# A change to a kernel

A Trainium2 kernel in Tile. Each change is traced through the code before it is run; then its result is given, and at the end why.

## The inputs

From the reference program:

~~~python
D_MODEL = 2048
BATCH = 1
SEQ = 512
DEPTH = 1
MEM_LEN = 256
HEAD_DIM = 64
A_WIDTH = 3 * D_MODEL // 8
A_HEADS = A_WIDTH // HEAD_DIM
A_PATTERNS = ((128, 1), (512, 4), (2048, 16))
B_WIDTH = D_MODEL // 4
B_HEADS = B_WIDTH // HEAD_DIM
BLOCK_Q = 128
C_HEADS = 4
C_VW = 3 * D_MODEL // 8
C_DV = C_VW // C_HEADS
C_DK = C_DV // 2
C_KW = C_HEADS * C_DK
C_GATE_RANK = 16
C_GATE_TAU = 16.0
C_CHUNK = 64
MIX_WIDTH = A_WIDTH + B_WIDTH + C_VW
PROJ_SPLITS = (A_WIDTH, A_WIDTH, A_WIDTH, B_WIDTH, B_WIDTH, B_WIDTH, B_HEADS, C_KW, C_KW, C_VW, C_VW, C_GATE_RANK)
PROJ_WIDTH = sum(PROJ_SPLITS)
CROSS_HEADS = 4
CROSS_DH = 128
CROSS_WIDTH = CROSS_HEADS * CROSS_DH
D_FF = ((8 * D_MODEL // 3 + 127) // 128) * 128
CONV_W = 3
REL_BUCKETS = 32
REL_MAX_DIST = 2048
EPS = 1e-6
kernel_name = 'hybrid_dilated_fox_gla_block'
_drawn_inputs = setup_inputs
def setup_inputs(seed: int = 0) -> dict:
    key = jax.random.key(seed)
    ks = jax.random.split(key, 21)
    def nrm(k, shape, scale):
        return jax.random.normal(k, shape, jnp.float32) * scale
    def gain(k, shape):
        return 1.0 + 0.05 * jax.random.normal(k, shape, jnp.float32)
    return {
        'x': nrm(ks[0], (BATCH, SEQ, D_MODEL), 1.0),
        'mem': nrm(ks[1], (BATCH, MEM_LEN, D_MODEL), 1.0),
        'rel_table': nrm(ks[2], (REL_BUCKETS, A_HEADS), 0.5),
        'mem_norm': gain(ks[3], (D_MODEL,)),
        'norm_final': gain(ks[4], (D_MODEL,)),
        'norm_mix': gain(ks[5], (DEPTH, D_MODEL)),
        'w_in': nrm(ks[6], (DEPTH, D_MODEL, PROJ_WIDTH), D_MODEL ** -0.5),
        'f_bias': 3.0 + nrm(ks[7], (DEPTH, B_HEADS), 0.1),
        'c_gate_w2': nrm(ks[8], (DEPTH, C_GATE_RANK, C_KW), C_GATE_RANK ** -0.5),
        'c_gate_b': nrm(ks[9], (DEPTH, C_KW), 0.1),
        'c_norm': gain(ks[10], (DEPTH, C_DV)),
        'w_out': nrm(ks[11], (DEPTH, MIX_WIDTH, D_MODEL), MIX_WIDTH ** -0.5),
        'norm_cross': gain(ks[12], (DEPTH, D_MODEL)),
        'w_cq': nrm(ks[13], (DEPTH, D_MODEL, CROSS_WIDTH), D_MODEL ** -0.5),
        'w_ckv': nrm(ks[14], (DEPTH, D_MODEL, 2 * CROSS_WIDTH), D_MODEL ** -0.5),
        'w_co': nrm(ks[15], (DEPTH, CROSS_WIDTH, D_MODEL), CROSS_WIDTH ** -0.5),
        'norm_ffn': gain(ks[16], (DEPTH, D_MODEL)),
        'w_up': nrm(ks[17], (DEPTH, D_MODEL, 2 * D_FF), D_MODEL ** -0.5),
        'conv_w': nrm(ks[18], (DEPTH, CONV_W, D_FF), CONV_W ** -0.5),
        'conv_b': nrm(ks[19], (DEPTH, D_FF), 0.02),
        'w_down': nrm(ks[20], (DEPTH, D_FF, D_MODEL), D_FF ** -0.5),
    }
def setup_inputs(seed=0):
    import zlib
    import numpy as np
    out = dict(_drawn_inputs(seed))
    spreads = {}
    factors = {'mem_norm': 7.73,
     'f_bias': 54.48,
     'c_gate_b': 3.45,
     'c_norm': 2.95,
     'norm_cross': 8.0,
     'conv_b': 36.901,
     'norm_ffn': 8.0}
    for name, (base, spread) in spreads.items():
        noise = np.random.default_rng([zlib.crc32(name.encode()), seed]).standard_normal(out[name].shape)
        drawn = base * np.exp(spread * noise) if base else spread * noise
        out[name] = __import__('jax').numpy.asarray(drawn.astype(out[name].dtype))
    for name, factor in factors.items():
        out[name] = (out[name] * factor).astype(out[name].dtype)
    return out
~~~

## The kernel

This version passes the check below. Parts that the changes do not touch are left out, as marked.

~~~python
import math
from collections import deque
from contextlib import ExitStack
import numpy as np
import concourse.bacc as bacc
import concourse.bass as bass
import concourse.tile as tile
from concourse import mybir
from concourse.bass_utils import run_bass_kernel_spmd
F32 = mybir.dt.float32
F32R = mybir.dt.float32r
I32 = mybir.dt.int32
AF = mybir.ActivationFunctionType
ALU = mybir.AluOpType
AX = mybir.AxisListType
P = 128
D = 2048
KT = D // P
S = 512
NT = S // P
MEM = 256
MT = MEM // P
EPS = 1e-6
DH = 64
A_HEADS = 12
B_HEADS = 8
A_PAIRS = A_HEADS // 2
B_PAIRS = B_HEADS // 2
C_HEADS = 4
C_DK = 96
C_DV = 192
RANK = 16
TAU = 16.0
X_HEADS = 4
X_DH = 128
D_FF = 5504
FT = D_FF // P
FB = 4
LEVELS = (64, 32, 16, 8, 4, 2, 1)
A_PATTERNS = ((128, 1), (512, 4), (2048, 16))
REL_BUCKETS = 32
REL_MAX_DIST = 2048
NEG = -1e30
WR = 3
WS = 4
QB = 2
PB = 1
SB = 2
G0 = 3 * P + B_HEADS + RANK
GX = 640
O_QA, O_KA, O_VA = 0, 768, 1536
O_QB, O_KB, O_VB = 2304, 2816, 3328
O_F = 3840
O_QC, O_KC, O_VC, O_RC, O_GL = 3848, 4232, 4616, 5384, 6152
MIX_ORDER = list(range(10, 16)) + list(range(0, 10))
def _units_out(w, cols):
    k, n = w.shape[0] // P, len(cols) // P
    a = w[:, cols].reshape(k // 8, 8, P, n, P)
    return a.transpose(3, 0, 2, 1, 4).reshape(n * (k // 8), P, 8 * P)
def _units_nat(w, cols):
    a = w[:, cols].reshape(KT // 2, 2, P, len(cols))
    return a.transpose(0, 2, 1, 3).reshape(KT // 2, P, 2 * len(cols))
def _units_wide(w, k0, kn):
    a = w[k0 * P:(k0 + kn) * P].reshape(kn, P, 8, 2, P)
    return a.transpose(2, 1, 3, 0, 4).reshape(8, P, kn * 256)
def _t5_bucket(dist):
    max_exact = REL_BUCKETS // 2
    d = np.maximum(dist, 1).astype(np.float32)
    large = max_exact + (np.log(d / max_exact) / math.log(REL_MAX_DIST / max_exact)
                         * (REL_BUCKETS - max_exact)).astype(np.int32)
    return np.where(dist < max_exact, dist, np.minimum(large, REL_BUCKETS - 1)).astype(np.int32)
def _constants():
# ... lines 73 to 81 left out
    lnm[ok] = np.log(count[ok].astype(np.float64)).astype(f)
    lnm = np.repeat(lnm[None], A_HEADS, 0)
    tri = np.where(np.arange(P)[None, :] <= np.arange(P)[:, None], 0.0, NEG).astype(f)
    lmask = np.zeros((P, len(LEVELS) * 64 + P), np.int32)
# ... lines 86 to 108 left out
    def heads_c(o):
        return np.concatenate([np.concatenate([r(o + 96 * h, o + 96 * (h + 1)),
                                               r(o + 288 + 32 * h, o + 288 + 32 * (h + 1))]) for h in range(3)])
# ... lines 112 to 144 left out
def _view(t, off, dims):
    return bass.AP(t.tensor, t.offset + off, [list(t.ap[0])] + [list(d) for d in dims])
class _Trunk:
    def __init__(self, tc, es, d, out):
        self.tc, self.es, self.nc, self.d, self.out = tc, es, tc.nc, d, out
        nc = tc.nc
        self.con = es.enter_context(tc.tile_pool(name="con", bufs=1))
        self.wp = es.enter_context(tc.tile_pool(name="wp", bufs=1))
        self.xp = es.enter_context(tc.tile_pool(name="xp", bufs=1))
        self.mc = es.enter_context(tc.tile_pool(name="mc", bufs=1))
        self.ps = es.enter_context(tc.tile_pool(name="ps", bufs=1, space=bass.MemoryType.PSUM))
        self.dr = es.enter_context(tc.tile_pool(name="dr", bufs=1, space=bass.MemoryType.DRAM))
        self.bg = deque()
        nc.scalar.preload_act_table_set("natural_log_exp_and_others")
        con = self.con
        self.gains = con.tile([P, 5 * KT], F32, name="gains")
        nc.scalar.dma_start(out=self.gains, in_=d["gains"])
        self.ident = con.tile([P, P], F32, name="ident")
        nc.scalar.dma_start(out=self.ident, in_=d["c_ident"])
        self.ones = con.tile([P, P], F32, name="ones")
        nc.gpsimd.memset(self.ones, 1.0)
        self.mhalf = con.tile([P, 16], F32, name="mhalf")
        nc.gpsimd.memset(self.mhalf, -0.5)
        self.conv = con.tile([P, 4 * FT], F32, name="conv")
        self.tri = con.tile([P, P], F32, name="tri")
    def pool(self, es, name, side):
        return es.enter_context(self.tc.tile_pool(name=name, bufs=1, side=side, reuse_waits="tile"))
    def stream(self, k):
        pool = self.mc if k < 6 else self.mab
        return pool.tile([P, S], F32, name="str", tag="str", bufs=6 if k < 6 else 10)
    def weave(self, n):
        while n > 0 and self.bg:
            try:
                next(self.bg[0])
                n -= 1
            except StopIteration:
                self.bg.popleft()
    def flush(self):
        self.weave(1 << 30)
    def acc(self):
        return self.ps.tile([P, S], F32, name="acc", tag="acc", bufs=4)
    def pst(self, tag):
        return self.ps.tile([P, S], F32, name="ps" + tag, tag="att", bufs=4)
    def gain(self, i, k):
        return self.gains[:, i * KT + k:i * KT + k + 1]
    def xslot(self, n=S):
        hi = self.xp.tile([P, n], F32R, name="xhi", tag="xhi", bufs=KT, padded_shape=[P, S])
        lo = self.xp.tile([P, n], F32R, name="xlo", tag="xlo", bufs=KT, padded_shape=[P, S])
        return hi, lo
    def split(self, src, n=S):
        nc = self.nc
        hi, lo = self.xslot(n)
        nc.scalar.activation(hi, src, AF.Copy)
        nc.vector.tensor_tensor(lo, src, hi.bitcast(F32), op=ALU.subtract)
        return hi, lo
    def split_gain(self, src, g, n=S):
        nc = self.nc
        hi, lo = self.xslot(n)
        nc.scalar.activation(hi, src, AF.Copy, scale=g)
        nc.vector.scalar_tensor_tensor(lo, src, g, hi.bitcast(F32), op0=ALU.mult, op1=ALU.subtract)
        return hi, lo
    def weights(self, src, pieces=1, keep=False):
        nc = self.nc
        n = src.shape[-1]
        raw = self.wp.tile([P, n], F32, name="wraw", tag="wraw", bufs=WR, padded_shape=[P, 1024])
# ... lines 210 to 212 left out
        parts = []
        for i in range(2):
# ... lines 215 to 217 left out
            else:
                hi = self.wp.tile([P, n // 2], F32R, name="whi", tag="whi", bufs=WS, padded_shape=[P, 512])
                lo = self.wp.tile([P, n // 2], F32R, name="wlo", tag="wlo", bufs=WS, padded_shape=[P, 512])
# ... lines 221 to 223 left out
        def get(off, w):
            h, o = divmod(off, n // 2)
            return parts[h][0][:, o:o + w], parts[h][1][:, o:o + w]
        return get
    def mm3(self, out, lh, ll, rh, rl, start, stop):
        nc = self.nc
        nc.tensor.matmul(out, lh, rh, start=start, stop=False)
        nc.tensor.matmul(out, lh, rl, start=False, stop=False)
        nc.tensor.matmul(out, ll, rh, start=False, stop=stop)
    def out_units(self, src, nt, xs, evac, n=S):
        box = {}
        halves = len(xs) // 8
        def unit(half):
            if half == 0:
                box["ps"] = self.acc()
            w = self.weights(src[nt * halves + half])
            for kk in range(8):
                k = half * 8 + kk
                wh, wl = w(kk * P, P)
                self.mm3(box["ps"][:, :n], wh, wl, xs[k][0], xs[k][1], k == 0, k == len(xs) - 1)
            if half == halves - 1:
                evac(box["ps"])
        return [lambda h=h: unit(h) for h in range(halves)]
    def nat_units(self, src, u0, xs, tiles, evac, pieces=False):
        box = {}
        def unit(u):
            if u == 0:
                box["ps"] = [self.acc() for _ in range(tiles)]
            w = self.weights(src[u0 + u], 2 if pieces and u == 0 else 1)
            n = src.shape[-1] // 2
            for t in range(tiles):
                for kk in range(2):
                    k = 2 * u + kk
                    wh, wl = w(kk * n, n)
                    tt = slice(t * P, (t + 1) * P)
                    xh, xl = xs(k)
                    o = box["ps"][t][:, :n]
                    self.nc.tensor.matmul(o, xh[:, tt], wh, start=(k == 0), stop=False)
                    self.nc.tensor.matmul(o, xh[:, tt], wl, start=False, stop=False)
                    self.nc.tensor.matmul(o, xl[:, tt], wh, start=False, stop=(k == KT - 1))
                if u == KT // 2 - 1:
                    evac(t, box["ps"][t])
        return [lambda u=u: unit(u) for u in range(KT // 2)]
    def run(self, units, n=0):
        for u in units:
            u()
            self.weave(n)
    def stats(self, parts, n, name, pool=None):
        nc = self.nc
        tl = n // P
        ss = self.pst("T")
        for t in range(tl):
            for i, a in enumerate(parts):
                nc.tensor.matmul(ss[:, t:t + 1], a[:, t * P:(t + 1) * P], self.ones[:, 0:1],
                                 start=(i == 0), stop=(i == len(parts) - 1))
        rs = self.con.tile([P, tl], F32, name="rs" + name)
        nc.vector.tensor_scalar(rs, ss[:, :tl], 1.0 / D, EPS, op0=ALU.mult, op1=ALU.add)
        nc.gpsimd.tensor_tensor(rs, rs, self.mhalf[:, :tl], op=ALU.pow)
        bc = self.pst("T")
        for t in range(tl):
            dg = self.con.tile([P, P], F32, name="diag", tag="diag", bufs=2)
            nc.vector.tensor_scalar(dg, self.ident, rs[:, t:t + 1], None, op0=ALU.mult)
            nc.tensor.matmul(bc[:, t * P:(t + 1) * P], self.ones, dg, start=True, stop=True)
        big = (pool or self.con).tile([P, n], F32, name="R", tag="R", bufs=1)
        nc.scalar.activation(big, bc[:, :n], AF.Copy)
        return rs, big
    def pretile(self, shape, i):
        return self.pre.tile(shape, F32, name="ls%d" % i, tag="ls%d" % i, bufs=1, padded_shape=[shape[0], GX])
    def neg_log_sigmoid(self, z, shape):
        nc = self.nc
        p = shape[0]
        def t(i):
            return self.pretile(shape, i)
        mn, e, u, w = t(0), t(1), t(2), t(3)
        nc.vector.tensor_scalar(mn, z, 0.0, None, op0=ALU.min)
        nc.vector.scalar_tensor_tensor(e, mn, 2.0, z, op0=ALU.mult, op1=ALU.subtract)
        nc.scalar.activation(e, e, AF.Exp)
        nc.vector.tensor_scalar(u, e, 1.0, None, op0=ALU.add)
        nc.vector.scalar_tensor_tensor(w, u, 1.0, e, op0=ALU.subtract, op1=ALU.subtract)
        nc.scalar.activation(u, u, AF.Ln)
        nc.vector.tensor_tensor(w, w, mn, op=ALU.add)
        nc.vector.tensor_tensor(u, u, w, op=ALU.subtract)
        return u
    def attend(self, qf, kf, e, vv, bias, mix):
# ... lines 308 to 310 left out
        qs = ab.tile([P, S], F32R, name="qs", tag="qs", bufs=SB)
        kh = ab.tile([P, S], F32R, name="kh", tag="kh", bufs=SB)
        kl = ab.tile([P, S], F32R, name="kl", tag="kl", bufs=SB)
        nc.scalar.activation(qs[a], qf[a], AF.Copy)
        nc.scalar.activation(kh[a], kf[a], AF.Copy)
        nc.scalar.activation(kh[o], kf[a], AF.Copy)
        nc.vector.tensor_tensor(qs[o], qf[a], qs[a].bitcast(F32), op=ALU.subtract)
        nc.vector.tensor_tensor(kl[a], kf[a], kh[a].bitcast(F32), op=ALU.subtract)
        yield
        pth = ab.tile([P, 1664], F32R, name="pth", tag="pth", bufs=PB)
        ptl = ab.tile([P, 1664], F32R, name="ptl", tag="ptl", bufs=PB)
        nm = ab.tile([P, NT], F32, name="nm", tag="nm", bufs=3)
        sm = ab.tile([P, NT], F32, name="sm", tag="sm", bufs=3)
        pts = {}
        def scores(t):
            n = P * (t + 1)
            sc = self.pst("S")
            tt = slice(t * P, n)
            nc.tensor.matmul(sc[:, :n], qs[:, tt], kh[:, :n], start=True, stop=False)
            nc.tensor.matmul(sc[:, :n], qs[a, tt], kl[a, :n], start=False, stop=True)
            pt = pts[t] = ab.tile([P, n], F32, name="pt", tag="pt", bufs=4, padded_shape=[P, S])
            nc.vector.tensor_tensor_reduce(pt, sc[:, :n], bias(t), -1.0, 1e38, ALU.add, ALU.min, nm[:, t:t + 1])
            nc.scalar.activation(pt, pt, AF.Exp, scale=-1.0, bias=nm[:, t:t + 1], accum_out=sm[:, t:t + 1])
            nc.vector.reciprocal(sm[:, t:t + 1], sm[:, t:t + 1])
            nc.vector.tensor_scalar(pt, pt, sm[:, t:t + 1], None, op0=ALU.mult)
        def turn(t):
            n, pt = P * (t + 1), pts[t]
            tp = self.pst("T")
            for b in range(t + 1):
                nc.tensor.transpose(tp[:, b * P:(b + 1) * P], pt[:, b * P:(b + 1) * P], self.ident)
            hv = _view(pth, t * P, [[384, t + 1], [1, P]])
            lv = _view(ptl, t * P, [[384, t + 1], [1, P]])
            tv = tp[:, :n].rearrange("p (b c) -> p b c", c=P)
            nc.scalar.activation(hv, tv, AF.Copy)
            nc.vector.tensor_tensor(lv, tv, hv.bitcast(F32), op=ALU.subtract)
# ... lines 346 to 354 left out
        tmp = ab.tile([P, S], F32, name="ot", tag="pt", bufs=4)
# ... lines 356 to 358 left out
    def bias_a(self, h):
        nc = self.nc
        m = self.ab.tile([P, S], F32, name="ba", tag="ba", bufs=2)
        src = bass.AP(self.skew.tensor, self.skew.offset + h * P * GX + P - 1, [[GX - 1, P], [1, S]])
        nc.scalar.dma_start(out=m, in_=src)
        return lambda t: m[:, 384 - P * t:]
    def bias_b(self, h):
        nc = self.nc
        cb = self.ab.tile([P, S], F32, name="ba", tag="ba", bufs=2)
        nc.scalar.dma_start(out=cb, in_=bass.AP(self.cdr.tensor, self.cdr.offset + h * S, [[0, P], [1, S]]))
        def get(t):
            b = self.ab.tile([P, P * (t + 1)], F32, name="bb", tag="pt", bufs=4, padded_shape=[P, S])
            ci = self.cnat[:, t, h:h + 1]
            if t:
                nc.vector.tensor_scalar(b[:, :P * t], cb[:, :P * t], ci, None, op0=ALU.subtract)
            nc.vector.scalar_tensor_tensor(b[:, P * t:], cb[:, P * t:P * (t + 1)], ci, self.tri,
                                           op0=ALU.subtract, op1=ALU.add)
            return b
        return get
    def pair(self, qf, kf, vv, bias, h0, mix):
        for e in range(2):
            yield from self.attend(qf, kf, e, vv, bias(h0 + e), mix)
    def qk_units(self, src, p, group, xs):
        box = {}
        def evac_q(ps):
            box["q"] = self.ab.tile([P, S], F32, name="qf", tag="qf", bufs=QB)
            self.nc.vector.scalar_tensor_tensor(box["q"], ps, DH ** -0.5, self.R, op0=ALU.mult, op1=ALU.mult)
        def evac_k(ps):
            box["k"] = self.ab.tile([P, S], F32, name="kf", tag="kf", bufs=QB)
            self.nc.vector.tensor_tensor(box["k"], ps, self.R, op=ALU.mult)
            mi = p if group == "a" else A_PAIRS + p
            self.mix[mi] = self.stream(6)
            self.bg.append(self.pair(box["q"], box["k"], self.vv[group][p],
                                     self.bias_a if group == "a" else self.bias_b, 2 * p, self.mix[mi]))
        return self.out_units(src, 2 * p, xs, evac_q) + self.out_units(src, 2 * p + 1, xs, evac_k)
    def evac_v(self, t, ps, group, p0, pn):
        nc = self.nc
        for i in range(pn):
            if t == 0:
                self.vv[group][p0 + i] = self.vvp.tile([P, NT, 2 * P], F32R, name="vv", tag="vv", bufs=6)
            vv = self.vv[group][p0 + i]
            src = ps[:, i * P:(i + 1) * P].rearrange("p (e c) -> p e c", c=DH)
            base = vv[:, t, 0:1]
            hi = _view(base, 0, [[192, 2], [1, DH]])
            lo = _view(base, DH, [[DH, 2], [1, DH]])
            rs = self.rs[:, t:t + 1]
            nc.scalar.activation(hi, src, AF.Copy, scale=rs)
            nc.vector.scalar_tensor_tensor(lo, src, rs, hi.bitcast(F32), op0=ALU.mult, op1=ALU.subtract)
    def gates(self):
        nc, gl = self.nc, self.pre
        d = self.d
        w2 = gl.tile([RANK, C_HEADS * C_DK], F32, name="w2")
        nc.scalar.dma_start(out=w2, in_=d["c_w2"])
        gb = gl.tile([C_DK, C_HEADS], F32, name="gb")
        nc.scalar.dma_start(out=gb, in_=d["c_gb"])
        sm = gl.tile([C_DK, S], F32, name="smask")
# ... lines 415 to 418 left out
        glT = gl.tile([RANK, S], F32, name="glT")
        nc.vector.tensor_copy(glT, tp[:RANK, :])
        yield
        for h in range(C_HEADS):
            z = self.pst("O")
            nc.tensor.matmul(z[:C_DK, :], w2[:, h * C_DK:(h + 1) * C_DK], glT, start=True, stop=True)
            zs = gl.tile([C_DK, S], F32, name="zs", tag="zs", bufs=1)
# ... lines 426 to 430 left out
    def forget(self):
        nc, gl = self.nc, self.pre
        fb = self.con.tile([B_HEADS, 1], F32, name="fb")
# ... lines 434 to 437 left out
        z = gl.tile([B_HEADS, S], F32, name="fz", tag="zs", bufs=1)
        nc.vector.tensor_scalar(z, tp[:B_HEADS, :], fb, None, op0=ALU.add)
        n = self.neg_log_sigmoid(z, [B_HEADS, S])
        one = gl.tile([B_HEADS, S], F32, name="fone", tag="zs", bufs=1)
        nc.gpsimd.memset(one, 1.0)
        cn = gl.tile([B_HEADS, S], F32, name="cn")
        nc.vector.tensor_tensor_scan(cn, one, n, 0.0, ALU.mult, ALU.add)
        self.cdr = self.dr.tile([B_HEADS, S], F32, name="cdr")
# ... lines 446 to 451 left out
        self.cnat = self.con.tile([P, NT, B_HEADS], F32, name="cnat")
        nc.vector.tensor_copy(self.cnat, tq[:, :NT * B_HEADS].rearrange("p (t h) -> p t h", h=B_HEADS))
        yield
    def rel_bias(self):
        nc, gl = self.nc, self.pre
        oh = self.pretile([REL_BUCKETS, GX], 0)
        nc.scalar.dma_start(out=oh, in_=self.d["c_onehot"])
        ln = self.pretile([A_HEADS, GX], 1)
        nc.scalar.dma_start(out=ln, in_=self.d["c_lnm"])
        tb = gl.tile([REL_BUCKETS, A_HEADS], F32, name="tb")
        nc.scalar.dma_start(out=tb, in_=self.d["rel_table"])
        gr = self.pretile([A_HEADS, GX], 2)
        for c, n in ((0, 512), (512, 128)):
            g = self.pst("O")
            nc.tensor.matmul(g[:A_HEADS, :n], tb, oh[:, c:c + n], start=True, stop=True)
            nc.vector.tensor_tensor(gr[:, c:c + n], g[:A_HEADS, :n], ln[:, c:c + n], op=ALU.add)
        self.grev = self.dr.tile([A_HEADS, GX], F32, name="grev")
        nc.scalar.dma_start(out=self.grev, in_=gr)
        self.skew = self.dr.tile([A_HEADS, P, GX], F32, name="skew")
        nc.scalar.dma_start(out=self.skew, in_=bass.AP(self.grev.tensor, self.grev.offset,
                                                       [[GX, A_HEADS], [0, P], [1, GX]]))
        yield
    def gla(self):
        nc, gl = self.nc, self.core
        lm = gl.tile([P, len(LEVELS) * 64 + P], I32, name="lmask")
        nc.scalar.dma_start(out=lm, in_=self.d["c_lmask"])
        nrm = gl.tile([P, 6], F32, name="cnrm")
        nc.scalar.dma_start(out=nrm, in_=self.d["c_nrm"])
        on = [self.gv[:, c, :] for c in range(NT)]
        ss = gl.tile([P, NT, C_HEADS], F32, name="oss")
        def w(name, shape=(C_DK, S), bufs=1):
            return gl.tile(list(shape), F32, name=name, tag=name, bufs=bufs)
        ke = gl.tile([C_DK, S], F32, name="ke")
        nc.gpsimd.memset(ke, 0.0)
        for h in range(C_HEADS):
            q, k, b = self.gq[h], self.gk[h], self.gb[h]
            at = w("at", (P, NT, P), 1)
            nc.gpsimd.memset(at, 0.0)
            for li, s in enumerate(LEVELS):
                def cut(a, half):
                    return a.rearrange("p (n f s) -> p n f s", f=2, s=s)[:, :, half, :]
                nb = S // (2 * s)
                ref = cut(b, 0)[:, :, s - 1:s]
                refb = ref.broadcast_to([C_DK, nb, s]) if s > 1 else ref
                e = w("e", (C_DK, 2, S // 2), 2)
                e0 = e[:, 0, :].rearrange("p (n s) -> p n s", s=s)
                e1 = e[:, 1, :].rearrange("p (n s) -> p n s", s=s)
                qe = w("qe", (C_DK, S // 2), 2)
                nc.vector.tensor_tensor(e0, refb, cut(b, 1), op=ALU.subtract)
                if s > 1:
                    nc.vector.tensor_tensor(e1, cut(b, 0), refb, op=ALU.subtract)
                    nc.scalar.activation(e, e, AF.Exp, scale=1.0 / TAU)
                    nc.gpsimd.tensor_tensor(cut(ke, 0), cut(k, 0), e1, op=ALU.mult)
                    kk = ke
                else:
                    nc.scalar.activation(e[:, 0, :], e[:, 0, :], AF.Exp, scale=1.0 / TAU)
                    kk = k
                nc.gpsimd.tensor_tensor(qe.rearrange("p (n s) -> p n s", s=s), cut(q, 1), e0, op=ALU.mult)
                yield
                sc = self.pst("S")
                for c in range(NT):
                    nc.tensor.matmul(sc[:, c * 64:(c + 1) * 64], kk[:, c * P:(c + 1) * P],
                                     qe[:, c * 64:(c + 1) * 64], start=True, stop=True)
                av = at.rearrange("p c (n f s) -> p c n f s", f=2, s=s)[:, :, :, 1, :]
                mv = lm[:, li * 64:(li + 1) * 64].rearrange("p (n s) -> p n s", s=s)
# ... lines 517 to 519 left out
                yield
            sc = self.pst("S")
            for c in range(NT):
                cc = slice(c * P, (c + 1) * P)
                nc.tensor.matmul(sc[:, cc], k[:, cc], q[:, cc], start=True, stop=True)
            mv = lm[:, len(LEVELS) * 64:].unsqueeze(1).broadcast_to([P, NT, P])
            nc.vector.copy_predicated(at, mv, sc.rearrange("p (c i) -> p c i", c=NT))
            eb = w("eb")
            nc.scalar.activation(eb, b, AF.Exp, scale=-1.0 / TAU)
            qb = w("qb")
            nc.gpsimd.tensor_tensor(qb, q, eb, op=ALU.mult)
            kx = w("kx", (C_DK, 3, P))
            b4 = b.rearrange("p (c i) -> p c i", c=NT)
            nc.vector.tensor_tensor(kx, b4[:, 0:3, :], b4[:, 0:3, P - 1:P].broadcast_to([C_DK, 3, P]),
                                    op=ALU.subtract)
            last = nc.scalar.activation(kx, kx, AF.Exp, scale=1.0 / TAU)
            nc.gpsimd.tensor_tensor(kx, kx, k.rearrange("p (c i) -> p c i", c=NT)[:, 0:3, :], op=ALU.mult)
            yield
            tp = self.pst("T")
            for c in range(3):
                nc.tensor.transpose(tp[:, c * C_DK:(c + 1) * C_DK], kx[:, c, :], self.ident[:C_DK, :C_DK])
            kn = w("kn", (P, 3 * C_DK))
            nc.scalar.activation(kn, tp[:, :3 * C_DK], AF.Copy)
            yield
            hv = slice(h * C_DV, (h + 1) * C_DV)
            st = None
            for c in range(NT):
                cc = slice(c * P, (c + 1) * P)
# ... lines 548 to 569 left out
        for c in range(NT):
            for h in range(C_HEADS):
                hv = slice(h * C_DV, (h + 1) * C_DV)
                nc.vector.tensor_scalar(on[c][:, hv], on[c][:, hv], ss[:, c, h:h + 1], None, op0=ALU.mult)
            yield
        with self.tc.issue_after(last.ins):
# ... lines 576 to 578 left out
        for m in range(6):
            mx = self.mix[10 + m]
            tp = self.pst("T")
            for c in range(NT):
                nc.tensor.transpose(tp[:, c * P:(c + 1) * P], on[c][:, m * P:(m + 1) * P], self.ident)
            nc.vector.scalar_tensor_tensor(mx, tp, nrm[:, m:m + 1], mx, op0=ALU.mult, op1=ALU.mult)
            yield
    def mixer(self):
# ... lines 587 to 590 left out
        es_pre, es_core = ExitStack(), ExitStack()
        self.vvp = self.pool(es_vv, "vvp", "right")
        gl = self.pool(es_gl, "gl", "right")
        self.pre = self.pool(es_pre, "pre", "right")
        self.fg = gl.tile([P, NT, B_HEADS + RANK], F32, name="fg")
        self.gq, self.gk, self.gb = [], [], []
        for h in range(C_HEADS):
            for g, n in ((self.gq, "gq"), (self.gk, "gk"), (self.gb, "gb")):
                g.append(gl.tile([C_DK, S], F32, name=n + str(h)))
        self.gv = gl.tile([P, NT, C_HEADS * C_DV], F32, name="gv")
        xs = {}
        parts = [self.pretile([P, S], i) for i in range(2)]
        def xtile(k):
            if k not in xs:
                raw = self.raw_tile(d["xT"], k, S, k == 0)
                xs[k] = self.split_gain(raw, self.gain(0, k))
                self.square(k, raw, parts, lambda n: self.pretile([P, n], 2 + k % 2))
                if k == KT - 1:
                    self.rs, self.R = self.stats(parts, S, "x")
            return xs[k]
        def evac_first(t, ps):
            self.evac_v(t, ps, "a", 0, 3)
            nc.scalar.activation(self.fg[:, t, :], ps[:, 384:G0], AF.Copy, scale=self.rs[:, t:t + 1])
        self.run(self.nat_units(d["w_first"], 0, xtile, NT, evac_first, True))
        nc.scalar.dma_start(out=self.tri, in_=d["c_tri"])
        nc.scalar.dma_start(out=self.conv, in_=d["conv"])
        xl = [xs[k] for k in range(KT)]
        def evac_c(dst, scale, j):
            def f(ps):
                for rows, o, h in ((96, 0, j), (32, 96, 3)):
                    src = ps[o:o + rows]
                    dv = dst[h] if h < 3 else dst[3][32 * j:32 * j + 32]
                    r = self.R[o:o + rows]
                    if scale is None:
                        nc.vector.tensor_tensor(dv, src, r, op=ALU.mult)
                    else:
                        nc.vector.scalar_tensor_tensor(dv, src, scale, r, op0=ALU.mult, op1=ALU.mult)
            return f
        self.bg.append(self.gates())
        self.bg.append(self.forget())
        self.bg.append(self.rel_bias())
        for j in range(6):
            self.run(self.out_units(d["w_qkc"], j, xl,
                                    evac_c(self.gq if j < 3 else self.gk, C_DK ** -0.5 if j < 3 else None, j % 3)), 2)
        for i in range(2):
            def evac_vc(t, ps, i=i):
                nc.scalar.activation(self.gv[:, t, 384 * i:384 * (i + 1)], ps[:, :384], AF.Copy,
                                     scale=self.rs[:, t:t + 1])
            self.run(self.nat_units(d["w_vc"], 8 * i, lambda k: xl[k], NT, evac_vc), 1)
        self.flush()
        es_pre.close()
        self.core = self.pool(es_core, "core", "right")
        self.bg.append(self.gla())
        for m in range(6):
            def evac_r(ps, m=m):
                self.mix[10 + m] = self.stream(0)
                nc.vector.tensor_tensor(self.mix[10 + m], ps, self.R, op=ALU.mult)
            self.run(self.out_units(d["w_rc"], m, xl, evac_r), 5)
        self.run(self.nat_units(d["w_va"], 0, lambda k: xl[k], NT, lambda t, ps: self.evac_v(t, ps, "a", 3, 3)), 4)
        self.flush()
        es_core.close()
        es_gl.close()
        self.mab = self.pool(self.es, "mab", "left")
        self.ab = self.pool(es_ab, "ab", "right")
        for p in range(A_PAIRS):
            self.run(self.qk_units(d["w_qka"], p, "a", xl), 5)
        self.run(self.nat_units(d["w_vb"], 0, lambda k: xl[k], NT, lambda t, ps: self.evac_v(t, ps, "b", 0, 4)), 3)
        for p in range(B_PAIRS):
            self.run(self.qk_units(d["w_qkb"], p, "b", xl), 5)
        order = MIX_ORDER
        ms = {}
        def mtile(i):
            if i not in ms:
                ms[i] = self.split(self.mix[order[i]])
            return ms[i]
        self.x1 = [None] * KT
        sqs = self.sqs = [self.con.tile([P, S], F32, name="sq%d" % i, tag="sq%d" % i) for i in range(2)]
        def evac_o(dt):
            def f(ps):
                self.resid(dt, ps, None, sqs, lambda n: self.ab.tile([P, n], F32, name="sqt", tag="pt", bufs=4))
            return f
        class Lazy:
            def __len__(s):
                return KT
            def __getitem__(s, k):
                return mtile(k)
        units = [self.out_units(d["w_o"], n, Lazy(), evac_o(n)) for n in range(KT)]
        seq = [units[n][0] for n in range(4)] + [units[n][1] for n in range(4)]
        for n in range(4, KT):
            seq += units[n]
        for i, u in enumerate(seq):
            if i == 4:
                self.flush()
            u()
            if i < 4:
                self.weave(5)
        es_ab.close()
        es_vv.close()
    def resid(self, dt, ps, prev, sqs, tmp=None):
        nc = self.nc
        x1 = self.stream(dt) if prev is None else prev
        if prev is None:
            nc.vector.tensor_tensor(x1, ps, self.raw_tile(self.d["xT"], dt, S), op=ALU.add)
            self.x1[dt] = x1
        else:
            nc.vector.tensor_tensor(x1, ps, x1, op=ALU.add)
        if sqs is not None:
            self.square(dt, x1, sqs, tmp)
    def raw_tile(self, src, k, n, split=False):
        per = 1024 // n
        if k % per == 0:
            self.raw = self.wp.tile([P, per, n], F32, name="xraw", tag="wraw", bufs=WR, padded_shape=[P, 1024 // n, n])
            if split:
                for i in range(per):
                    self.nc.sync.dma_start(out=self.raw[:, i, :], in_=src[k // per, :, i, :])
            else:
                self.nc.sync.dma_start(out=self.raw, in_=src[k // per])
        return self.raw[:, k % per, :]
    def square(self, dt, x, sqs, tmp):
        nc = self.nc
        if dt < 2:
            nc.gpsimd.tensor_tensor(sqs[dt], x, x, op=ALU.mult)
        else:
            n = x.shape[-1]
            sq = tmp(n)
            nc.scalar.activation(sq, x, AF.Square)
            eng = nc.vector if dt % 2 else nc.gpsimd
            eng.tensor_tensor(sqs[dt % 2], sqs[dt % 2], sq, op=ALU.add)
    def cross(self):
        nc, d, tc = self.nc, self.d, self.tc
        es = ExitStack()
        cx = self.pool(es, "cx", "right")
        parts = [cx.tile([P, MEM], F32, name="msq%d" % i) for i in range(2)]
        ms = {}
        st = {}
        def mtile(k):
            if k not in ms:
                raw = self.raw_tile(d["memT"], k, MEM)
                ms[k] = self.split_gain(raw, self.gain(4, k), MEM)
                self.square(k, raw, parts, lambda n: cx.tile([P, n], F32, name="msqt", tag="msqt", bufs=2))
                if k == KT - 1:
                    st["rs"], st["R"] = self.stats(parts, MEM, "m", cx)
            return ms[k]
        class Lazy:
            def __len__(s):
                return KT
            def __getitem__(s, k):
                return mtile(k)
        kh, kl = {}, {}
        def evac_k(h):
            def f(ps):
                kf = cx.tile([P, MEM], F32, name="kf", tag="kf", bufs=2)
                nc.vector.tensor_tensor(kf, ps[:, :MEM], st["R"], op=ALU.mult)
                kh[h] = cx.tile([P, MEM], F32R, name="ckh%d" % h)
                kl[h] = cx.tile([P, MEM], F32R, name="ckl%d" % h)
                nc.scalar.activation(kh[h], kf, AF.Copy)
                nc.vector.tensor_tensor(kl[h], kf, kh[h].bitcast(F32), op=ALU.subtract)
            return f
        cks = [self.out_units(d["w_ck"], h, Lazy(), evac_k(h), MEM) for h in range(X_HEADS)]
        self.run([u[0] for u in cks])
        _, R = self.stats(self.sqs, S, "c")
        self.run([u[1] for u in cks])
        vh = [cx.tile([P, S], F32R, name="cvh%d" % i) for i in range(MT)]
        vl = [cx.tile([P, S], F32R, name="cvl%d" % i) for i in range(MT)]
        def evac_v(t, ps):
            rs = st["rs"][:, t:t + 1]
            nc.scalar.activation(vh[t], ps, AF.Copy, scale=rs)
            nc.vector.scalar_tensor_tensor(vl[t], ps, rs, vh[t].bitcast(F32), op0=ALU.mult, op1=ALU.subtract)
        self.run(self.nat_units(d["w_cv"], 0, mtile, MT, evac_v))
        hs = [self.split_gain(self.x1[k], self.gain(1, k)) for k in range(KT)]
        oT = {}
        def head(h, qf):
            qh = cx.tile([P, S], F32R, name="cqh", tag="cqh", bufs=2)
            ql = cx.tile([P, S], F32R, name="cql", tag="cql", bufs=2)
            nc.scalar.activation(qh, qf, AF.Copy)
            nc.vector.tensor_tensor(ql, qf, qh.bitcast(F32), op=ALU.subtract)
            pth = cx.tile([P, MT, S], F32R, name="cpth", tag="cpth", bufs=2)
            ptl = cx.tile([P, MT, S], F32R, name="cptl", tag="cptl", bufs=2)
            nm = cx.tile([P, NT], F32, name="cnm", tag="cnm", bufs=2)
            sm = cx.tile([P, NT], F32, name="csm", tag="csm", bufs=2)
            yield
            for t in range(NT):
                tt = slice(t * P, (t + 1) * P)
                sc = self.pst("S")
                self.mm3(sc[:, :MEM], qh[:, tt], ql[:, tt], kh[h], kl[h], True, True)
                nc.vector.tensor_reduce(nm[:, t:t + 1], sc[:, :MEM], axis=AX.X, op=ALU.max, negate=True)
                pt = cx.tile([P, MEM], F32, name="cpt", tag="cpt", bufs=3)
                nc.scalar.activation(pt, sc[:, :MEM], AF.Exp, bias=nm[:, t:t + 1], accum_out=sm[:, t:t + 1])
                nc.vector.reciprocal(sm[:, t:t + 1], sm[:, t:t + 1])
                nc.vector.tensor_scalar(pt, pt, sm[:, t:t + 1], None, op0=ALU.mult)
                tp = self.pst("T")
                for b in range(MT):
                    nc.tensor.transpose(tp[:, b * P:(b + 1) * P], pt[:, b * P:(b + 1) * P], self.ident)
                tv = tp[:, :MEM].rearrange("p (b c) -> p b c", c=P)
                nc.scalar.activation(pth[:, :, tt], tv, AF.Copy)
                nc.vector.tensor_tensor(ptl[:, :, tt], tv, pth[:, :, tt].bitcast(F32), op=ALU.subtract)
                yield
            po = self.pst("O")
            hc = slice(h * X_DH, (h + 1) * X_DH)
            for b in range(MT):
# ... lines 791 to 793 left out
        def evac_q(h):
            def f(ps):
                qf = cx.tile([P, S], F32, name="cqf", tag="cqf", bufs=2)
                nc.vector.scalar_tensor_tensor(qf, ps, X_DH ** -0.5, R, op0=ALU.mult, op1=ALU.mult)
                self.bg.append(head(h, qf))
            return f
# ... lines 800 to 802 left out
        sqs = self.sqs = [self.con.tile([P, S], F32, name="sq%d" % i, tag="sq%d" % i) for i in range(2)]
        self.hf = {}
        for u in range(8):
            w = self.weights(d["w_co"][u])
            pss = [self.acc(), self.acc()]
            for half in range(2):
# ... lines 809 to 812 left out
                self.resid(dt, pss[half], self.x1[dt], sqs, lambda n: cx.tile([P, n], F32, name="xsqt", tag="xsqt", bufs=2))
# ... lines 814 to 818 left out
    def ffn(self):
        nc, d, tc = self.nc, self.d, self.tc
        es = ExitStack()
        fp = self.pool(es, "fp", "right")
        hs = [self.hf[k] for k in range(KT)]
        gT = {}
        gps = [fp.tile([P, S + 2], F32, name="gp%d" % i) for i in range(2)]
        for g in gps:
            nc.gpsimd.memset(g[:, 0:2], 0.0)
        def cw(i, f):
            return self.conv[:, i * FT + f:i * FT + f + 1]
        def up(f):
            box = {}
            def evac_val(ps):
                box["v"] = fp.tile([P, S], F32, name="val", tag="val", bufs=2)
                nc.vector.tensor_tensor(box["v"], ps, self.R, op=ALU.mult)
            def evac_gate(ps):
                gp = gps[f % 2]
                c = fp.tile([P, S], F32, name="cv", tag="cv", bufs=2)
                nc.vector.tensor_tensor(gp[:, 2:], ps, self.R, op=ALU.mult)
                nc.vector.tensor_scalar(c, gp[:, 0:S], cw(0, f), cw(3, f), op0=ALU.mult, op1=ALU.add)
                nc.vector.scalar_tensor_tensor(c, gp[:, 1:S + 1], cw(1, f), c, op0=ALU.mult, op1=ALU.add)
                nc.vector.scalar_tensor_tensor(c, gp[:, 2:S + 2], cw(2, f), c, op0=ALU.mult, op1=ALU.add)
                nc.scalar.activation(c, c, AF.Silu)
                nc.vector.tensor_tensor(c, c, box["v"], op=ALU.mult)
                gh = fp.tile([P, S], F32R, name="gh", tag="gh", bufs=10)
                gl = fp.tile([P, S], F32R, name="gl", tag="gl", bufs=10)
                nc.scalar.activation(gh, c, AF.Copy)
                nc.vector.tensor_tensor(gl, c, gh.bitcast(F32), op=ALU.subtract)
                gT[f] = (gh, gl)
            return (self.out_units(d["w_up"], 2 * f, hs, evac_val)
                    + self.out_units(d["w_up"], 2 * f + 1, hs, evac_gate))
        tags = ["S", "T", "S", "O"]
        def down(src, b, kn, u, evac, tok=slice(0, S)):
            w = self.weights(src)
            n = tok.stop - tok.start
            for half in range(2):
                dt = 2 * u + half
                ps = self.pst(tags[dt % 4])
                for k in range(kn):
                    wh, wl = w((half * kn + k) * P, P)
                    gh, gl = gT[b * FB + k]
                    self.mm3(ps[:, :n], wh, wl, gh[:, tok], gl[:, tok], k == 0, k == kn - 1)
                evac(dt, ps[:, :n])
        nb = FT // FB
        pend = deque()
        lag = 4
        for b in range(nb + 1):
            kn = min(FB, FT - b * FB)
            for f in range(b * FB, b * FB + kn):
                for i, u in enumerate(up(f)):
                    u()
                    if f == 0 and i == 0:
                        _, self.R = self.stats(self.sqs, S, "f")
                    if i % 2 == 1 and pend and (len(pend) > lag or b == nb):
                        pend.popleft()()
            if b < nb:
                for u in range(8):
                    pend.append(lambda b=b, u=u: down(
                        d["w_dn"][b * 8 + u], b, FB, u, lambda dt, ps: self.resid(dt, ps, self.x1[dt], None)))
        while pend:
            pend.popleft()()
        kn = FT % FB
        ws = [self.weights(d["w_dl"][u], keep=True) for u in range(8)]
        tw = S // 2
        toks = [slice(hf * tw, (hf + 1) * tw) for hf in range(2)]
        sqs = [[fp.tile([P, tw], F32, name="fsq%d_%d" % (hf, i)) for i in range(2)] for hf in range(2)]
        def finish(hf, dt):
            tok = toks[hf]
            ps = self.pst("D")[:, :tw]
            for k in range(kn):
                wh, wl = ws[dt // 2]((dt % 2 * kn + k) * P, P)
                gh, gl = gT[nb * FB + k]
                self.mm3(ps, wh, wl, gh[:, tok], gl[:, tok], k == 0, k == kn - 1)
            x = self.x1[dt][:, tok]
            nc.vector.tensor_tensor(x, ps, x, op=ALU.add)
            self.square(dt, x, sqs[hf], lambda n: fp.tile([P, n], F32, name="fsqt", tag="fsqt", bufs=2))
            nc.scalar.activation(x, x, AF.Copy, scale=self.gain(3, dt))
        def write(hf):
            tok = toks[hf]
            _, R = self.stats(sqs[hf], tw, "o%d" % hf, fp)
            for dt in range(0, KT, 2):
                o = fp.tile([P, 2, tw], F32, name="o", tag="o", bufs=4)
                for i in range(2):
                    eng = nc.gpsimd if dt % 4 == 2 and i else nc.vector
                    eng.tensor_tensor(o[:, i, :], self.x1[dt + i][:, tok], R, op=ALU.mult)
                dst = self.out[dt * P:(dt + 2) * P, tok].rearrange("(i p) t -> p i t", p=P)
                (nc.sync if dt % 4 else nc.scalar).dma_start(out=dst, in_=o)
        for dt in range(KT):
            finish(0, dt)
        for dt in range(KT):
            finish(1, dt)
            if dt == 6:
                write(0)
        write(1)
        es.close()
def build(tc, d, out):
    with ExitStack() as es:
        t = _Trunk(tc, es, d, out)
        t.mixer()
        t.cross()
        t.ffn()
def kernel(**inputs):
# ... lines 922 to 925 left out
    for name, a in arrays.items():
        feed["in_" + name] = a
        d[name] = nc.dram_tensor("in_" + name, a.shape, mybir.dt.from_np(a.dtype), kind="ExternalInput").ap()
    out = nc.dram_tensor("out_0_dram", (D, S), F32, kind="ExternalOutput").ap()
    with tile.TileContext(nc, schedule_with_timeline_sim=True) as tc:
        build(tc, d, out)
    r = run_bass_kernel_spmd(nc, [feed], core_ids=[0])
    return np.ascontiguousarray(r.results[0]["out_0_dram"].T).reshape(1, S, D)
~~~

## The check

Each version is built for the chip and then run in the instruction-level simulator with its race detector on. The run must end, and the outputs must be finite and agree with the reference within bounds. A version can fail by a data race, a semaphore race, a deadlock, NaN or inf, wrong values, a read of memory that it has not written, or a refusal by the build. The simulator fills memory that was never written with NaN and refuses most reads of bytes that still belong to an earlier tile. Tile gives a tile its slot at its first write; tiles of one tag take their slots in the order in which the code first writes them, while other ready work may be reordered; a deadlock over slots is found when the kernel is built.

## Change 1, to the kernel above

~~~diff
--- before.py
+++ after.py
@@ -44,6 +44,14 @@
 WR = 3
 WS = 4
 QB = 2
+W_G = 2
+W_V = 1
+W_R = 5
+W_VA = 4
+W_A = 4
+W_VB = 3
+W_B = 5
+W_O = 3
 PB = 1
 SB = 2
 G0 = 3 * P + B_HEADS + RANK
@@ -279,14 +287,16 @@
         rs = self.con.tile([P, tl], F32, name="rs" + name)
         nc.vector.tensor_scalar(rs, ss[:, :tl], 1.0 / D, EPS, op0=ALU.mult, op1=ALU.add)
         nc.gpsimd.tensor_tensor(rs, rs, self.mhalf[:, :tl], op=ALU.pow)
-        bc = self.pst("T")
-        for t in range(tl):
-            dg = self.con.tile([P, P], F32, name="diag", tag="diag", bufs=2)
-            nc.vector.tensor_scalar(dg, self.ident, rs[:, t:t + 1], None, op0=ALU.mult)
-            nc.tensor.matmul(bc[:, t * P:(t + 1) * P], self.ones, dg, start=True, stop=True)
-        big = (pool or self.con).tile([P, n], F32, name="R", tag="R", bufs=1)
-        nc.scalar.activation(big, bc[:, :n], AF.Copy)
-        return rs, big
+        def spread():
+            bc = self.pst("T")
+            for t in range(tl):
+                dg = self.con.tile([P, P], F32, name="diag", tag="diag", bufs=2)
+                nc.vector.tensor_scalar(dg, self.ident, rs[:, t:t + 1], None, op0=ALU.mult)
+                nc.tensor.matmul(bc[:, t * P:(t + 1) * P], self.ones, dg, start=True, stop=True)
+            big = (pool or self.con).tile([P, n], F32, name="R", tag="R", bufs=1)
+            nc.scalar.activation(big, bc[:, :n], AF.Copy)
+            return big
+        return rs, spread
     def pretile(self, shape, i):
         return self.pre.tile(shape, F32, name="ls%d" % i, tag="ls%d" % i, bufs=1, padded_shape=[shape[0], GX])
     def neg_log_sigmoid(self, z, shape):
@@ -501,12 +511,12 @@
                 if s > 1:
                     nc.vector.tensor_tensor(e1, cut(b, 0), refb, op=ALU.subtract)
                     nc.scalar.activation(e, e, AF.Exp, scale=1.0 / TAU)
-                    nc.gpsimd.tensor_tensor(cut(ke, 0), cut(k, 0), e1, op=ALU.mult)
+                    nc.vector.tensor_tensor(cut(ke, 0), cut(k, 0), e1, op=ALU.mult)
                     kk = ke
                 else:
                     nc.scalar.activation(e[:, 0, :], e[:, 0, :], AF.Exp, scale=1.0 / TAU)
                     kk = k
-                nc.gpsimd.tensor_tensor(qe.rearrange("p (n s) -> p n s", s=s), cut(q, 1), e0, op=ALU.mult)
+                nc.vector.tensor_tensor(qe.rearrange("p (n s) -> p n s", s=s), cut(q, 1), e0, op=ALU.mult)
                 yield
                 sc = self.pst("S")
                 for c in range(NT):
@@ -606,7 +616,8 @@
                 xs[k] = self.split_gain(raw, self.gain(0, k))
                 self.square(k, raw, parts, lambda n: self.pretile([P, n], 2 + k % 2))
                 if k == KT - 1:
-                    self.rs, self.R = self.stats(parts, S, "x")
+                    self.rs, spread = self.stats(parts, S, "x")
+                    self.R = spread()
             return xs[k]
         def evac_first(t, ps):
             self.evac_v(t, ps, "a", 0, 3)
@@ -631,12 +642,12 @@
         self.bg.append(self.rel_bias())
         for j in range(6):
             self.run(self.out_units(d["w_qkc"], j, xl,
-                                    evac_c(self.gq if j < 3 else self.gk, C_DK ** -0.5 if j < 3 else None, j % 3)), 2)
+                                    evac_c(self.gq if j < 3 else self.gk, C_DK ** -0.5 if j < 3 else None, j % 3)), W_G)
         for i in range(2):
             def evac_vc(t, ps, i=i):
                 nc.scalar.activation(self.gv[:, t, 384 * i:384 * (i + 1)], ps[:, :384], AF.Copy,
                                      scale=self.rs[:, t:t + 1])
-            self.run(self.nat_units(d["w_vc"], 8 * i, lambda k: xl[k], NT, evac_vc), 1)
+            self.run(self.nat_units(d["w_vc"], 8 * i, lambda k: xl[k], NT, evac_vc), W_V)
         self.flush()
         es_pre.close()
         self.core = self.pool(es_core, "core", "right")
@@ -645,18 +656,18 @@
             def evac_r(ps, m=m):
                 self.mix[10 + m] = self.stream(0)
                 nc.vector.tensor_tensor(self.mix[10 + m], ps, self.R, op=ALU.mult)
-            self.run(self.out_units(d["w_rc"], m, xl, evac_r), 5)
-        self.run(self.nat_units(d["w_va"], 0, lambda k: xl[k], NT, lambda t, ps: self.evac_v(t, ps, "a", 3, 3)), 4)
+            self.run(self.out_units(d["w_rc"], m, xl, evac_r), W_R)
+        self.run(self.nat_units(d["w_va"], 0, lambda k: xl[k], NT, lambda t, ps: self.evac_v(t, ps, "a", 3, 3)), W_VA)
         self.flush()
         es_core.close()
         es_gl.close()
         self.mab = self.pool(self.es, "mab", "left")
         self.ab = self.pool(es_ab, "ab", "right")
         for p in range(A_PAIRS):
-            self.run(self.qk_units(d["w_qka"], p, "a", xl), 5)
-        self.run(self.nat_units(d["w_vb"], 0, lambda k: xl[k], NT, lambda t, ps: self.evac_v(t, ps, "b", 0, 4)), 3)
+            self.run(self.qk_units(d["w_qka"], p, "a", xl), W_A)
+        self.run(self.nat_units(d["w_vb"], 0, lambda k: xl[k], NT, lambda t, ps: self.evac_v(t, ps, "b", 0, 4)), W_VB)
         for p in range(B_PAIRS):
-            self.run(self.qk_units(d["w_qkb"], p, "b", xl), 5)
+            self.run(self.qk_units(d["w_qkb"], p, "b", xl), W_B)
         order = MIX_ORDER
         ms = {}
         def mtile(i):
@@ -683,7 +694,7 @@
                 self.flush()
             u()
             if i < 4:
-                self.weave(5)
+                self.weave(W_O)
         es_ab.close()
         es_vv.close()
     def resid(self, dt, ps, prev, sqs, tmp=None):
@@ -729,7 +740,7 @@
                 ms[k] = self.split_gain(raw, self.gain(4, k), MEM)
                 self.square(k, raw, parts, lambda n: cx.tile([P, n], F32, name="msqt", tag="msqt", bufs=2))
                 if k == KT - 1:
-                    st["rs"], st["R"] = self.stats(parts, MEM, "m", cx)
+                    st["rs"], st["spread"] = self.stats(parts, MEM, "m", cx)
             return ms[k]
         class Lazy:
             def __len__(s):
@@ -740,6 +751,8 @@
         def evac_k(h):
             def f(ps):
                 kf = cx.tile([P, MEM], F32, name="kf", tag="kf", bufs=2)
+                if "R" not in st:
+                    st["R"] = st["spread"]()
                 nc.vector.tensor_tensor(kf, ps[:, :MEM], st["R"], op=ALU.mult)
                 kh[h] = cx.tile([P, MEM], F32R, name="ckh%d" % h)
                 kl[h] = cx.tile([P, MEM], F32R, name="ckl%d" % h)
@@ -747,9 +760,11 @@
                 nc.vector.tensor_tensor(kl[h], kf, kh[h].bitcast(F32), op=ALU.subtract)
             return f
         cks = [self.out_units(d["w_ck"], h, Lazy(), evac_k(h), MEM) for h in range(X_HEADS)]
+        _, spread = self.stats(self.sqs, S, "c")
         self.run([u[0] for u in cks])
-        _, R = self.stats(self.sqs, S, "c")
-        self.run([u[1] for u in cks])
+        R = spread()
+        for h, u in enumerate(cks):
+            u[1]()
         vh = [cx.tile([P, S], F32R, name="cvh%d" % i) for i in range(MT)]
         vl = [cx.tile([P, S], F32R, name="cvl%d" % i) for i in range(MT)]
         def evac_v(t, ps):
@@ -867,9 +882,9 @@
             kn = min(FB, FT - b * FB)
             for f in range(b * FB, b * FB + kn):
                 for i, u in enumerate(up(f)):
+                    if f == 0 and i == 1:
+                        self.R = self.stats(self.sqs, S, "f")[1]()
                     u()
-                    if f == 0 and i == 0:
-                        _, self.R = self.stats(self.sqs, S, "f")
                     if i % 2 == 1 and pend and (len(pend) > lag or b == nb):
                         pend.popleft()()
             if b < nb:
@@ -893,23 +908,32 @@
             x = self.x1[dt][:, tok]
             nc.vector.tensor_tensor(x, ps, x, op=ALU.add)
             self.square(dt, x, sqs[hf], lambda n: fp.tile([P, n], F32, name="fsqt", tag="fsqt", bufs=2))
-            nc.scalar.activation(x, x, AF.Copy, scale=self.gain(3, dt))
+            if dt % 4 == 3:
+                nc.scalar.activation(x, x, AF.Copy, scale=self.gain(3, dt))
         def write(hf):
             tok = toks[hf]
-            _, R = self.stats(sqs[hf], tw, "o%d" % hf, fp)
+            R = spreads[hf]()
             for dt in range(0, KT, 2):
-                o = fp.tile([P, 2, tw], F32, name="o", tag="o", bufs=4)
+                o = fp.tile([P, 2, tw], F32, name="o", tag="o", bufs=7)
                 for i in range(2):
-                    eng = nc.gpsimd if dt % 4 == 2 and i else nc.vector
-                    eng.tensor_tensor(o[:, i, :], self.x1[dt + i][:, tok], R, op=ALU.mult)
+                    x = self.x1[dt + i][:, tok]
+                    if (dt + i) % 4 == 3:
+                        nc.gpsimd.tensor_tensor(o[:, i, :], x, R, op=ALU.mult)
+                    else:
+                        nc.vector.scalar_tensor_tensor(o[:, i, :], x, self.gain(3, dt + i), R,
+                                                       op0=ALU.mult, op1=ALU.mult)
                 dst = self.out[dt * P:(dt + 2) * P, tok].rearrange("(i p) t -> p i t", p=P)
                 (nc.sync if dt % 4 else nc.scalar).dma_start(out=dst, in_=o)
+        spreads = {}
         for dt in range(KT):
             finish(0, dt)
         for dt in range(KT):
             finish(1, dt)
+            if dt == 3:
+                spreads[0] = self.stats(sqs[0], tw, "o0", fp)[1]
             if dt == 6:
                 write(0)
+        spreads[1] = self.stats(sqs[1], tw, "o1", fp)[1]
         write(1)
         es.close()
 def build(tc, d, out):
~~~

### Trace

1. The diff, hunk by hunk.
   - Constants `W_G` to `W_O` are added. They equal the old literals except `W_A` (5 to 4) and `W_O` (5 to 3).
   - `stats` now returns `rs, spread`. The second half (an "att" bank, `diag`, `R`) moves into the closure.
   - `gla`: the `ke` and `qe` products go from gpsimd to vector.
   - `xtile`: `spread()` is called at once.
   - `run` calls take the constants, and `weave(W_O)` replaces `weave(5)`.
   - `cross`: `st["spread"]` is called lazily in `evac_k`. Stats "c" is issued before the first `cks` units and its spread after them.
   - `ffn`: stats "f" moves to just before unit 1.
   - `finish` scales only where `dt % 4 == 3`.
   - `write` takes `spreads[hf]()`, fuses the gain for the other tiles, and `o` has 7 buffers.

2. `stats` callers: does every one unpack the new pair correctly? There are six calls. "x" does `self.R = spread()`. "m" stores `st["spread"]`. "c" binds `spread`, then `R = spread()`. "f" uses `[1]()`. "o0" and "o1" store `[1]` in `spreads`. The closure captures `rs`, `tl`, `n`, `pool` and `name`'s tile per call, so a later `stats` does not change them. No caller still treats the closure as a tile.

3. Cross, order of "m" and "c". Each `cks[h]` has 16//8 = 2 units. The four `u[0]` take k 0..7, so `mtile(15)` has not run. `R = spread()` for "c" follows. Then `cks[0][1]` runs k 8..15. At k 15, stats "m" sets `st["rs"]` and `st["spread"]`, and after the last matmul `evac_k(0)` finds no "R" in `st` and calls it. Heads 1 to 3 reuse `st["R"]`. `evac_v` reads `st["rs"]` later. Every name is bound before its first read. `self.run` with n=0 wove nothing, so the plain loop is the same.

4. Slots in cross. The four `acc` banks are held by the open `cks` groups, while stats uses "att" with 4 banks. `ss` "c" is freed by the `rs` read and `bc` by the copy to `big`. Could "R" of bufs 1 in `con` block? The "c" tile replaces the "x" tile, whose readers were all issued in the mixer; "m" uses `cx`. `sq0` and `sq1` are complete, because `evac_o(15)` precedes `cross`, and their replacements are allocated only after the reads of "c". There is no cycle.

5. Ffn stats "f". `up(0)` gives val halves at i=0,1 and gate halves at i=2,3. `evac_val` runs at the end of unit 1 and reads `self.R`, which is assigned just before unit 1. This is the same place in the instruction stream as after unit 0.

6. GLA on vector. For s=64: `nb`=4, `cut(k, 0)`, `e1` and `cut(ke, 0)` are [96, 4, 64]. For s=2: [96, 128, 2]. For s=1 only `qe` is computed, [96, 256, 1]. All are fp32 in SBUF and start at partition 0. The Trainium skill warns of a hang for Vector operations whose two SBUF inputs start in different quadrants; here both start in quadrant 0. The product follows the `Exp` across engines, and the gpsimd `memset` of `ke` precedes the vector write; Tile tracks both through the tiles. `last`, used by `issue_after`, stays an activation.

7. Weaving with `W_A`=4: could the foreground overtake `qf` (two buffers)? Let an attend have Y yields; the exact Y is in omitted lines. Pair 0 is appended in unit 3, before that unit's weave. Before `evac_q(p)` there have been 4 + 16(p-1) + 4 = 16p-8 steps. `qf` of p-2 is last read in the first segment of its second attend. At p=2 that needs Y+1 within 24; at p=5, 7Y+1 within 72, so Y up to 10. If it were exceeded, would it deadlock? Those readers need "att" banks, `ab` tags and earlier `vv`, none of which waits for the new `qf`. A held foreground evacuation keeps `acc` and weight slots that attend does not use. Tag order within the background is unchanged because the deque runs one generator at a time, so the late readers can be scheduled.

8. `vv` has 6 slots, and group b takes 4 in unit 7 of `w_vb`. Steps by then are 84 + 21 = 105 against 8Y for pairs 0 to 3, with the same independence. In the output projection, `seq[0..3]` read order 0..7, that is mix 10..15, 0 and 1, all issued much earlier. `flush()` at i=4 precedes mix 2..9 and every `evac_o` use of "pt". `W_O`=3 only shifts work into that flush.

9. Final norm arithmetic. Tiles with dt%4 of 0, 1, 2 stay unscaled and get x·gain·R in `write`; dt%4 of 3 are scaled in `finish` after `square` and get x·R on gpsimd. (dt+i)%4==3 selects exactly the scaled tiles: dt=2,i=1 gives 3; dt=14,i=1 gives 15. No gain is doubled or dropped. The new operation has [P,256] SBUF operands and a [P,1] fp32 scalar, legal for vector; gpsimd sees no PSUM.

10. Order at the tail. `sqs[0]` is complete after the first loop. Stats "o0" is issued at dt 3 and spread at dt 6 inside `write(0)`. `spreads` is bound before any call. "o1" follows `finish(1, 15)`. The halves use disjoint columns, and R in `fp` is renewed after `write(0)` reads it.

11. Space, `o` at 7 × 2048 = 14336 bytes.
    - `con`: 2624 + 1024 + 2048 + 4096 + 128 + about 224 = 10144.
    - `wp`: 12288 + 16384 = 28672. `xp`: 65536. `mc` and `mab`: 12288 + 20480.
    - Left total: 137120.
    - `fp`: gp 4160, val 4096, cv 4096, gh/gl 40960, fsq 4096, fsqt 2048, R 1024, o 14336 = 74816.
    - Sum: 211936, against 208 KiB = 212992 by the Trainium skill's SBUF page, which gives that figure as approximate. About 1 KiB is left.
    
    The `keep` tiles are in omitted lines. A separate 49152 bytes for them would have overflowed before the change, so they share listed slots.

12. Weighing: no race, lost value or cycle was found. The riskiest access is the deferred spread reading `rs`, closed by the per-call closure and by `if "R" not in st`. The seventh `o` buffer is the tightest resource and fits by the printed sizes. The forecast is a pass, with the build's space check as the residual risk.

Verdict before the run: it passes the check (chance of passing: 87 in 100).

### Result

The version passed the check.

## Why change 1 passed

A near version deadlocked:

~~~text
DeadlockException: Deadlock detected!
Tile R_8084 (needed by I-8085, InstActivation from kernel.py::289) is waiting for a slot of tag 'R' (without tag= or offset=, a tile's tag is its name) of pool 'con' (bufs=1); all of that tag's slots are held by R_514.
Tile whi_9261 (needed by I-9263, InstActivation from kernel.py::221) is waiting for a slot of tag 'whi' (without tag= or offset=, a tile's tag is its name) of pool 'wp' (bufs=4); all of that tag's slots are held by whi_9161, whi_9165, whi_9209, whi_9213.
[cut]
~~~

From that version to this one (the hunks that bear on the fault; 7 others are left out):

~~~diff
--- before.py
+++ after.py
@@ -875,9 +883,7 @@
             for f in range(b * FB, b * FB + kn):
                 for i, u in enumerate(up(f)):
+                    if f == 0 and i == 1:
+                        self.R = self.stats(self.sqs, S, "f")[1]()
                     u()
-                    if f == 0 and i == 0:
-                        _, spread = self.stats(self.sqs, S, "f")
-                    if f == 0 and i == 1:
-                        self.R = spread()
                     if i % 2 == 1 and pend and (len(pend) > lag or b == nb):
                         pend.popleft()()
~~~

The fragile place is the single `con` slot of tag "R", filled in turn by stats "x", "c" and "f". `cross` keeps its "c" result in a local `R`, so `self.R` still names the "x" tile when `ffn` begins. `up(0)`'s unit 1 ends with `evac_val`, which reads `self.R`. Here `self.R = self.stats(self.sqs, S, "f")[1]()` stands before `u()` at `i == 1`, so `evac_val` reads the "f" tile and the "x" tile's last reader lies in the mixer. Its slot is then free for "c".

In the near version `self.R = spread()` followed `u()` at `i == 1`. `evac_val` for f=0 therefore read the "x" tile. That prolonged R_514 into `ffn`, while `cross` needed the slot for "c", and the value being scaled in `ffn` depends on `cross`: a cycle. The message fits. "R" tiles are first written in code order and the slot is still held by R_514, so R_8084 is the "c" tile. The wait for `whi` is likely backed-up work behind it.

The rule, from the message and the code, is that a slot is released only after its tile's last use in the code, here its last reader. Had it been built, f=0's value would also have carried the "x" scale; not run.

On a chip. No chip run of this version is shown, and a pass in the simulator leaves that open.

The trace in hindsight. The forecast was right. Step 5 decided it: `evac_val` runs "at the end of unit 1 and reads `self.R`, which is assigned just before unit 1". Step 4 closed the other half, since the "x" tile's readers "were all issued in the mixer". It did not say that `self.R` still names the "x" tile on entering `ffn`, which is why those two facts belong together.

The recounts hold: 16p-8, 84 + 21 = 105, 74816, 137120 and 211936, with about 900 bytes left under about 212,800.

Step 7's attend length and step 11's `keep` tiles rest on left-out lines. The pass settles, for the simulator, both the space doubt and the lowered weave counts.

To carry over. When a statistic's broadcast is deferred into a closure, check that the closure runs before the first evacuation that reads the attribute it sets. With one slot per tag, a stale read also keeps the old tile alive and can block an intermediate tile of that tag.
